# Hybrid layer: gMLP, top-k sparse attention, memory attention, gated merge, projection

A Trainium2 kernel in Tile, and a series of changes to it. Each change is traced through the code, then its result is given.

Every product with a streamed weight matrix splits its fp32 operands into a high and a low float32r part and sums three matmuls in PSUM, with weights streamed through the `raw`, `whi` and `wlo` tiles of `wpool` and, in the Strassen-type products, through `hold` tiles as well. Side work such as attention, gating and transposes is written as generators in a FIFO, `tasks`, which `pump` and `finish` advance between matmul groups. The wide gate projections and the output projection use Strassen-type block products, whose block sums are made on VectorE. Pools are opened and closed in stages over the same SBUF, and Tile derives semaphores, slot releases and read/write order from the order in which the code traces the instructions.

## The inputs

The reference program's inputs, by name, type and shape:

~~~text
x: float32 [1, 512, 2048]
mem: float32 [1, 256, 2048]
positions: int32 [1, 512]
norm_gain: float32 [1, 2048]
w_in: float32 [1, 2048, 14928]
gmlp_ln_gain: float32 [1, 1024]
gmlp_ln_bias: float32 [1, 1024]
spatial_w: float32 [1, 8, 128, 128]
spatial_b: float32 [1, 8, 128]
w_branch_a: float32 [1, 1024, 2048]
q_norm_gain: float32 [1, 128]
k_norm_gain: float32 [1, 128]
idx_k_ln_gain: float32 [1, 64]
idx_k_ln_bias: float32 [1, 64]
w_branch_b: float32 [1, 1024, 2048]
mem_norm_gain: float32 [1, 2048]
w_mem_kv: float32 [1, 2048, 2048]
mem_q_norm_gain: float32 [1, 256]
mem_k_norm_gain: float32 [1, 256]
w_branch_m: float32 [1, 1024, 2048]
w_out: float32 [1, 2048, 2048]
~~~

## The kernel

This version passes the check below. Parts that the changes do not touch are left out, as marked.

~~~python
from collections import deque
from contextlib import ExitStack
import concourse.bass as bass
import concourse.tile as tile
from concourse import mybir
from concourse.masks import make_identity
from concourse._compat import with_exitstack
F32 = mybir.dt.float32
F32R = mybir.dt.float32r
BF16 = mybir.dt.bfloat16
I32 = mybir.dt.int32
AF = mybir.ActivationFunctionType
OP = mybir.AluOpType
AX = mybir.AxisListType
P = 128
D = 2048
T = 512
NT = T // P
KT = D // P
MEM = 256
EPS = 1e-6
TOPK = 128
WARM = 8
OPERANDS_AFTER = 88
FILL = -3.0e38
NEG = -1.0e30
O_AU, O_AV, O_AZ = 0, 1024, 2048
O_BQ, O_BK = 3072, 4096
O_BZ = 4608
O_IQ, O_IK = 5632, 6656
O_MQ, O_MZ = 6736, 7760
O_GA, O_GB, O_GM = 8784, 10832, 12880
D_IN = 14928
INV_FREQ = [
# ... lines 35 to 40 left out
    def __init__(self, tiles):
        self.tiles = tiles
    def __getitem__(self, key):
        p, k, c = key
        return self.tiles[k // 8][p, k % 8, c]
@with_exitstack
def hybrid_block(ctx: ExitStack, tc: tile.TileContext, a, out):
    nc = tc.nc
    V, S, G, PE, SP = nc.vector, nc.scalar, nc.gpsimd, nc.tensor, nc.sync
    pool = lambda name, bufs, **k: ctx.enter_context(tc.tile_pool(name=name, bufs=bufs, **k))
# ... lines 51 to 53 left out
    pool("operands_at", 1).tile([P, OPERANDS_AFTER], F32, name="operands_at")
    wpool = pool("wpool", 3)
    pools = {}
    def opened(*names_bufs, **k):
        stack = ExitStack()
        for name, bufs in names_bufs:
            space = {"space": bass.MemoryType.PSUM} if name.startswith("ps_") else {}
            pools[name] = stack.enter_context(tc.tile_pool(name=name, bufs=bufs, reuse_waits="tile", **space))
        return stack
    def big8(shape, dt=F32):
        return pools["big"].tile(shape, dt, tag="b8", name="b8",
                                 padded_shape=[P, 2048] if len(shape) == 2 else None)
    def big16(name, shape=(P, 8, T)):
        return pools["hpool"].tile(list(shape), F32R, tag="b16", name=name)
    def mid2(shape, dt=F32):
        return pools["mid"].tile(shape, dt, tag="s2", name="s2")
    def acc_bank():
        return pools["ps_acc"].tile([P, 512], F32, tag="acc", name="acc")
    def aux_bank():
        return pools["ps_aux"].tile([P, 512], F32, tag="aux", name="aux")
    stage_h = opened(("hpool", 4))
    stage = opened(("ypool", 1), ("big", 7), ("mid", 4), ("ps_acc", 4), ("ps_aux", 4))
    tasks = deque()
    def submit(gen):
        tasks.append(gen)
        return gen
    credit = [0]
    def pump(budget):
        credit[0] += budget
        while credit[0] > 0 and tasks:
            try:
                credit[0] -= next(tasks[0])
            except StopIteration:
                tasks.popleft()
        if not tasks:
            credit[0] = 0
    def finish(gen):
        while gen in tasks:
            credit[0] = 0
            pump(1)
    ident = const.tile([P, P], F32, name="ident")
    make_identity(nc, ident)
    def row_bcast(name, src, n, eng=G):
        t = const.tile([P, n], F32, name=name)
        eng.dma_start(t, src.partition_broadcast(P) if src.ndim == 1 else src.to_broadcast([P, n]))
        return t
    CK = 2
    def split(hi, lo, src):
        S.copy(hi, src)
        V.tensor_tensor(lo, src, hi.bitcast(F32), op=OP.subtract)
    def split_pair(raw, width=512):
        hi = wpool.tile([P, CK, 512], F32R, tag="whi", name="whi", bufs=3)
        lo = wpool.tile([P, CK, 512], F32R, tag="wlo", name="wlo", bufs=3)
        split(hi[:, :, :width], lo[:, :, :width], raw[:, :, :width])
        return hi, lo
    def chunks(w, c0, width, ktiles, with_load=None):
        wv = w.rearrange("(k p) c -> p k c", p=P)
        for k0 in range(0, ktiles, CK):
            raw = wpool.tile([P, CK, 512], F32, tag="raw", name="raw", bufs=4)
            if with_load:
                with_load(k0)
            for kk in range(CK) if with_load and k0 == 0 else (slice(0, CK),):
                k = k0 + kk if kk in range(CK) else slice(k0, k0 + CK)
                SP.dma_start(raw[:, kk, :width], wv[:, k, c0:c0 + width])
            hi, lo = split_pair(raw, width)
            for kk in range(CK):
                yield k0 + kk, hi[:, kk, :], lo[:, kk, :]
    def three(ps, lh, ll, rh, rl, first, last, **k):
        PE.matmul(ps, lhsT=lh, rhs=rh, start=first, stop=False, **k)
        PE.matmul(ps, lhsT=lh, rhs=rl, start=False, stop=False, **k)
        PE.matmul(ps, lhsT=ll, rhs=rh, start=False, stop=last, **k)
    def token_major(w, c0, act, ktiles, toks, width=512, budget=1900, make=None, with_load=None):
        ah, al = act
        ps = [acc_bank() for _ in toks]
        for k, hi, lo in chunks(w, c0, width, ktiles, with_load):
            if make:
                make(k)
            for i, t in enumerate(toks):
                ts = slice(t * P, (t + 1) * P)
                three(ps[i][:, :width], ah[:, k, ts], al[:, k, ts], hi[:, :width], lo[:, :width],
                      k == 0, k == ktiles - 1)
            pump(budget)
        return ps
    def feature_major(w, c0, act, ktiles, width=512, budget=1900):
        ah, al = act
        fs = [(f, min(P, width - f)) for f in range(0, width, P)]
        ps = [acc_bank() for _ in fs]
        for k, hi, lo in chunks(w, c0, width, ktiles):
            for i, (f, m) in enumerate(fs):
                PE.matmul(ps[i][:m], lhsT=hi[:, f:f + m], rhs=ah[:, k, :], start=(k == 0), stop=False)
                PE.matmul(ps[i][:m], lhsT=hi[:, f:f + m], rhs=al[:, k, :], start=False, stop=False)
                PE.matmul(ps[i][:m], lhsT=lo[:, f:f + m], rhs=ah[:, k, :], start=False, stop=(k == ktiles - 1))
            pump(budget)
        return ps
    def new_y():
        return (pools["ypool"].tile([P, 8, T], F32R, tag="yh", name="yh"), pools["ypool"].tile([P, 8, T], F32R, tag="yl", name="yl"))
    def turned(pair, src, c0):
        pt = aux_bank()
        for t in range(NT):
            PE.transpose(pt[:, t * P:(t + 1) * P], src[:, t, c0:c0 + P], ident)
        split(pair[0], pair[1], pt)
    def staggered(items, *stages):
        states = [list(it) for it in items]
        for i in range(len(states) + len(stages) - 1):
            for n in (0, *range(len(stages) - 1, 0, -1)):
                if 0 <= i - n < len(states):
                    yield stages[n](*states[i - n])
    def rstd(sums, n, scale, wide=False):
        if wide:
            t, r, u = mid2([P, n]), mid2([P, n]), mid2([P, n])
        else:
            t, r, u = (tiny.tile([P, n], F32, name=m, bufs=2) for m in ("rs_t", "rs_r", "rs_u"))
# ... lines 166 to 173 left out
    mTh = pools["ypool"].tile([P, KT, MEM], F32R, tag="yh", name="mTh")
    mTl = pools["ypool"].tile([P, KT, MEM], F32R, tag="yl", name="mTl")
    hT = hTh, hTl = tuple(Halves([big16(f"hT{n}") for kh in range(2)]) for n in "hl")
    w_in = a["w_in"]
    ones = const.tile([P, P], F32, name="ones")
    V.memset(ones, 1.0)
    warm = tiny.tile([P, 1], F32, name="warm", bufs=1)
# ... lines 181 to 184 left out
    mem_g = const.tile([P, KT], F32, name="mem_g")
    S.dma_start(mem_g, a["mem_norm_gain"])
    x_g = const.tile([P, KT], F32, name="x_g")
    S.dma_start(x_g, a["norm_gain"])
    score_all = const.tile([P, 9 * P], F32, name="score")
# ... lines 190 to 192 left out
    def mem_load(k):
        SP.dma_start(mem_raw[k // 8][:, k % 8:k % 8 + CK, :], a["mem"][:, k:k + CK, :])
    def mem_tile(k):
        m = mem_raw[k // 8][:, k % 8, :]
        S.activation(mTh[:, k, :], m, AF.Copy, scale=mem_g[:, k:k + 1])
        V.scalar_tensor_tensor(mTl[:, k, :], m, mem_g[:, k:k + 1], mTh[:, k, :].bitcast(F32),
                               op0=OP.mult, op1=OP.subtract)
        sq = mid2([P, MEM])
        G.tensor_tensor(sq, m, m, op=OP.mult)
        G.tensor_tensor(mem_sq, mem_sq, sq, op=OP.add)
    xs, x_sum, x_rb = [], [], []
    def x_squares():
        xs.extend(big8([P, 4, T]) for _ in range(4))
        x_sum.append(mid2([P, T]))
    def x_pair(k0):
        SP.dma_start(xs[k0 // 4][:, k0 % 4:k0 % 4 + 2, :], a["xT"][:, k0:k0 + 2, :])
        for k in (k0, k0 + 1):
            x = xs[k // 4][:, k % 4, :]
            sq = mid2([P, T]) if k else x_sum[0]
            S.activation(sq, x, AF.Square)
            if k:
                V.tensor_tensor(x_sum[0], x_sum[0], sq, op=OP.add)
    def x_scale():
        ss = aux_bank()
        PE.matmul(ss, lhsT=ones, rhs=x_sum[0], start=True, stop=True)
        x_rb.append(rstd(ss, T, 1.0 / D, wide=True))
    def x_tile(k):
        x = xs[k // 4][:, k % 4, :]
        V.scalar_tensor_tensor(x, x, x_g[:, k:k + 1], x_rb[0], op0=OP.mult, op1=OP.mult)
        split(hTh[:, k, :], hTl[:, k, :], x)
    inv = const.tile([P, 16], F32, name="inv")
    cc = const.tile([P, NT, 32], F32, name="cc")
    sn = const.tile([P, NT, 32], F32, name="sn")
    cc8 = const.tile([P, NT, 16], F32, name="cc8")
    sn8 = const.tile([P, NT, 16], F32, name="sn8")
    def rope_tables():
# ... lines 229 to 231 left out
        pos_i = const.tile([P, NT], I32, name="pos_i")
        SP.dma_start(pos_i, a["positions"].rearrange("b (t p) -> p (b t)", p=P), allow_slow_non_contiguous=True)
        pos = const.tile([P, NT], F32, name="pos")
        V.tensor_copy(pos, pos_i)
        ang = const.tile([P, NT, 16], F32, name="ang")
        kq = const.tile([P, NT, 16], F32, name="kq")
# ... lines 238 to 259 left out
    def rope(q, c, s, half, toks):
        n, h = q.shape[1], q.shape[2]
        sh = [P, n, h, half]
        tmp = mid2([P, n, h, 2 * half])
        bc = lambda x, lo: x[:, toks, None, lo:lo + half].to_broadcast(sh)
        V.tensor_tensor(tmp[:, :, :, 0:half], q[:, :, :, half:2 * half], bc(s, 0), op=OP.mult)
        V.tensor_tensor(tmp[:, :, :, half:], q[:, :, :, 0:half], bc(s, half), op=OP.mult)
        for o in (0, half):
            V.tensor_tensor(q[:, :, :, o:o + half], q[:, :, :, o:o + half], bc(c, o), op=OP.mult)
        V.tensor_tensor(q[:, :, :, 0:2 * half], q[:, :, :, 0:2 * half], tmp, op=OP.add)
    def head_norm(q, gain):
        n, h, d = q.shape[1:]
        ss = tiny.tile([P, n * h], F32, name="hn_ss")
# ... lines 273 to 288 left out
    def mem_scales():
        pt = aux_bank()
        for m in range(2):
            PE.matmul(pt[:, m:m + 1], lhsT=mem_sq[:, m * P:(m + 1) * P], rhs=ones[:, 0:1], start=True, stop=True)
        mem_r.append(rstd(pt[:, 0:2], 2, 1.0 / D))
    def mem_out(cg, ps):
        for m in range(2):
            scale = mem_r[0][:, m:m + 1]
            if cg < 2:
                S.activation(km[:, m, cg * 512:(cg + 1) * 512], ps[m], AF.Copy, scale=scale)
                continue
            if m == 0:
                vmx[cg - 2] = big8([P, 2, 2, 512], F32R)
            hi, lo = vmx[cg - 2][:, 0, m, :], vmx[cg - 2][:, 1, m, :]
            S.activation(hi, ps[m], AF.Copy, scale=scale)
            V.scalar_tensor_tensor(lo, ps[m], scale, hi.bitcast(F32), op0=OP.mult, op1=OP.subtract)
    def mem_evac(k):
        if k == 6:
            mem_scales()
            mem_out(0, mem_ps[0])
            x_squares()
        if k in (6, 9, 12):
            x_pair((k - 6) // 3 * 2)
    def x_pairs(k):
        if k % 3 == 0 and k < 15:
            x_pair(6 + k // 3 * 2)
    def late_scale(k):
        if k == 4:
            x_scale()
    hooks = (mem_tile, mem_evac, x_pairs, late_scale)
    mem_ps = []
    for cg in range(4):
        mem_ps.append(token_major(w_kv, cg * 512, mT, KT, (0, 1), budget=700, make=hooks[cg],
                                  with_load=None if cg else mem_load))
        if cg == 0:
            qg = row_bcast("qg", a["q_norm_gain"], P)
            kg = row_bcast("kg", a["k_norm_gain"], P)
# ... lines 326 to 328 left out
            ikb = row_bcast("ikb", a["idx_k_ln_bias"], 64)
        else:
            mem_out(cg, mem_ps[cg])
    y = new_y()
    kmx = [None, None]
    def mem_keys():
# ... lines 335 to 337 left out
        for g in range(2):
            kmx[g] = big8([P, 2, 4, MEM], F32R)
            for hd in range(0, 4, 2):
                pt = aux_bank().rearrange("p (a b) -> p a b", b=MEM)
# ... lines 342 to 348 left out
    iw = const.tile([P, NT, 16], F32, name="iw")
    bias_all = const.tile([P, 10 * P], BF16, name="bias")
    SC_AT = (None, 0, 2 * P, 5 * P)
    def packed(t, b, lead=0):
        o = 0 if b == 0 else SC_AT[b] + lead
        return t[:, o:o + (b + 1) * P]
    score = [None] + [packed(score_all, b) for b in range(1, NT)]
    bias = [packed(bias_all, b, P) for b in range(NT)]
    MQW = 368
    mem_q = [None, None]
    def run_of_queries(n, **kw):
        ps = token_major(w_in, O_IK + n * MQW, hT, KT, range(NT), width=MQW, **kw)
        for g in range(2):
# ... lines 362 to 365 left out
            if mem_q[g] is None:
                mem_q[g] = big8([P, NT, 512])
            at = lo - (O_MQ - O_IK) - g * 512
            for t in range(NT):
                S.copy(mem_q[g][:, t, at:at + hi - lo], ps[t][:, lo - n * MQW:hi - n * MQW])
        return ps
    def idx_keys(kx):
        x = kx[:, :, 0:64]
        st = tiny.tile([P, NT], F32, name="ik_s")
# ... lines 375 to 393 left out
    def idx_queries(g, q):
        rope(q.rearrange("p t (h d) -> p t h d", d=64), cc8, sn8, 8, slice(1, NT))
        yield 1500
        for half in range(2):
# ... lines 398 to 411 left out
            for b in range(1, NT):
                n = (b + 1) * P
                sc = score[b]
                for hh in range(4):
                    h = g * 8 + half * 4 + hh
                    pl = aux_bank()
                    qb = qT[:, hh, (b - 1) * P:b * P]
                    PE.matmul(pl[:, :n], lhsT=qb, rhs=ikh[:, :n], start=True, stop=False)
                    PE.matmul(pl[:, :n], lhsT=qb, rhs=ikl[:, :n], start=False, stop=True)
                    rel = mid2([P, T])
                    S.activation(rel[:, :n], pl[:, :n], AF.Relu)
                    w = iw[:, b, h:h + 1]
                    if h == 0:
                        V.tensor_scalar(sc, rel[:, :n], w, None, op0=OP.mult)
                    else:
                        V.scalar_tensor_tensor(sc, rel[:, :n], w, sc, op0=OP.mult, op1=OP.add)
                    yield 600
    submit(rope_tables())
    ps = run_of_queries(0, make=x_tile, budget=300)
    kx = mid2([P, NT, P])
    for t in range(NT):
        V.tensor_copy(kx[:, t, 0:64], ps[t][:, 0:64])
        V.tensor_scalar(iw[:, t, :], ps[t][:, 64:80], 0.03125, None, op0=OP.mult)
    submit(idx_keys(kx))
    mem_k = submit(mem_keys())
    for g in range(2):
        ps = token_major(w_in, O_IQ + g * 512, hT, KT, (1, 2, 3), budget=1200)
        q = big8([P, 3, 512])
        for i in range(3):
            S.copy(q[:, i, :], ps[i])
        submit(idx_queries(g, q))
    def causal(ap):
        G.affine_select(out=ap, in_=ap, pattern=[[-1, P]], compare_op=OP.is_ge, fill=NEG, base=0,
                        channel_multiplier=1)
    def top_k():
        G.memset(bias[0], 0.0)
        causal(bias[0])
        m8 = const.tile([P, 3, 8], F32, name="m8")
# ... lines 450 to 459 left out
        for b in range(1, NT):
            V.tensor_scalar(bias[b], score[b], FILL, NEG, op0=OP.not_equal, op1=OP.mult)
            causal(bias[b][:, b * P:(b + 1) * P])
            yield 500
    topk = submit(top_k())
    mem_qT = [(y[0][:, 4:8, :], y[1][:, 4:8, :]), None]
    def mem_queries(g, q):
        yield from head_norm(q.rearrange("p t (h d) -> p t h d", d=256), mqg)
        if g:
            mem_qT[g] = (big8([P, 4, T], F32R), big8([P, 4, T], F32R))
        for hd in range(4):
            turned((mem_qT[g][0][:, hd, :], mem_qT[g][1][:, hd, :]), q, hd * P)
            yield 700
    def mem_attention(g, zs, y):
# ... lines 474 to 476 left out
        def weights(t):
# ... lines 478 to 484 left out
            st = tiny.tile([P, 3, 2], F32, name="ma_st")
# ... lines 486 to 494 left out
        def turn(t):
            pr = prs.pop(t)
            if t % 2 == 0:
                pTs[t // 2] = big8([P, 2, 4, 2 * P], F32R)
            pT = pTs[t // 2]
            pt = aux_bank().rearrange("p (a b) -> p a b", b=P)
            for j in range(4):
                PE.transpose(pt[:, j, :], pr[:, j // 2, (j % 2) * P:(j % 2 + 1) * P], ident)
            ts = slice((t % 2) * P, (t % 2 + 1) * P)
            split(pT[:, 0, :, ts], pT[:, 1, :, ts], pt)
            return 700
# ... lines 506 to 522 left out
        yield from staggered([(t,) for t in range(NT)], weights, turn, values)
    finish(mem_k)
    for g in range(2):
        run_of_queries(g + 1, budget=1300)
        submit(mem_queries(g, mem_q[g]))
        ps = feature_major(w_in, O_MZ + g * 512, hT, KT)
        zs = big8([P, 4, T])
        for f in range(4):
            S.activation(zs[:, f, :], ps[f], AF.Silu)
        last = submit(mem_attention(g, zs, y))
    made_m = last
    ps = token_major(w_in, O_BK, hT, KT, range(NT))
    finish(made_m)
    y_kept = {}
    def keep_y(name, y):
        y_kept[name] = dram.tile([2, P, 8, T], F32, name="y_" + name)
        for n in range(2):
            for f in (0, 4):
                G.dma_start(y_kept[name][n, :, f:f + 4, :], y[n][:, f:f + 4, :].bitcast(F32))
    keep_y("m", y)
    k_raw = big8([P, NT, 256])
    kTx = big8([P, 2, 2, T], F32R)
    vx = big8([P, 2, NT, 256], F32R)
    for t in range(NT):
        S.copy(k_raw[:, t, :], ps[t][:, 0:256])
        split(vx[:, 0, t, :], vx[:, 1, t, :], ps[t][:, 256:512])
    def keys():
        k = k_raw.rearrange("p t (h d) -> p t h d", d=P)
        yield from head_norm(k, kg)
        rope(k, cc, sn, 16, slice(0, NT))
        yield 900
        for h in range(2):
            turned((kTx[:, 0, h, :], kTx[:, 1, h, :]), k_raw, h * P)
            yield 700
    submit(keys())
    def sparse_queries(q):
        qh = q.rearrange("p t (h d) -> p t h d", d=P)
        yield from head_norm(qh, qg)
        rope(qh, cc, sn, 16, slice(0, NT))
        yield 1800
    def sparse_attention(n, q, zs, y):
        for h0 in range(0, 4, 2):
            qT = big8([P, 2, 2, T], F32R)
            for h in range(2):
                turned((qT[:, 0, h, :], qT[:, 1, h, :]), q, (h0 + h) * P)
                yield 700
            pT = big8([P, 2, NT, 2, P], F32R)
            prs = {}
            def weights(b, h):
# ... lines 572 to 575 left out
                three(pl[:, :wide], qT[:, 0, h, bs], qT[:, 1, h, bs], kTx[:, 0, n, :wide], kTx[:, 1, n, :wide],
                      True, True)
                pr = prs[b, h] = mid2([P, T])
                st = tiny.tile([P, 4], F32, name="sa_st")
# ... lines 580 to 586 left out
            def turn(b, h):
                pr = prs.pop((b, h))
                pt = aux_bank().rearrange("p (a c) -> p a c", c=P)
                for j in range(b + 1):
                    PE.transpose(pt[:, j, :], pr[:, j * P:(j + 1) * P], ident)
                split(pT[:, 0, :b + 1, h, :], pT[:, 1, :b + 1, h, :], pt[:, :b + 1, :])
                return 1.1 * (b + 1) * P + 70
# ... lines 594 to 606 left out
            yield from staggered([(b, h) for b in range(NT) for h in range(2)], weights, turn, values)
    finish(topk)
    y = new_y()
    for n in range(2):
        ps = token_major(w_in, O_BQ + n * 512, hT, KT, range(NT))
        q = big8([P, NT, 512])
        for t in range(NT):
            S.copy(q[:, t, :], ps[t])
        submit(sparse_queries(q))
        ps = feature_major(w_in, O_BZ + n * 512, hT, KT)
        zs = big8([P, 4, T])
        for f in range(4):
            S.activation(zs[:, f, :], ps[f], AF.Silu)
        last = submit(sparse_attention(n, q, zs, y))
    made_b = last
    kept = {name: dram.tile([P, NT, n], F32, name="kept_" + name)
            for name, n in (("u", 1024), ("v", 1024), ("z", 1024), ("m", D), ("b", D), ("a", D))}
    ps = token_major(w_in, O_AU, hT, KT, range(NT), budget=2400)
    u = big8([P, NT, 512])
    for t in range(NT):
        S.activation(u[:, t, :], ps[t], AF.Gelu_apprx_tanh)
    G.dma_start(kept["u"][:, :, 0:512], u)
    finish(made_b)
    keep_y("b", y)
    stage.close()
    stage_s = opened(("big", 6), ("ps_aux", 2), ("ps_xyz", 3))
    stage = opened(("hold", 4), ("ev", 4))
    half = lambda t, kh, th: t.tiles[kh][:, :, th * 256:th * 256 + 256]
    ops = {"A11": (half(hTh, 0, 0), half(hTl, 0, 0)), "A12": (half(hTh, 1, 0), half(hTl, 1, 0)),
           "A22": (half(hTh, 1, 1), half(hTl, 1, 1)), "S1": (half(hTh, 0, 1), half(hTl, 0, 1))}
    for name in ("S2", "S3", "N4"):
        ops[name] = tuple(pools["big"].tile([P, 8, 256], F32R, tag="b8", name=name + n) for n in "hl")
    def bank():
        return pools["ps_xyz"].tile([P, 2, 512], F32, tag="xyz", name="xyz")
    def ev():
        return pools["ev"].tile([P, 2, 512], F32, tag="ev", name="ev")
    def held(tag):
        return pools["hold"].tile([P, CK, 512], F32, tag=tag, name=tag)
    s1_raw = [ev(), ev()]
    quad = lambda t: t.rearrange("p a c -> p (a c)").rearrange("p (k c) -> p k c", c=256)
    def block_sums():
        for j in (0, 4):
            raw = []
            for i, (kh, th) in enumerate(((0, 0), (1, 0), (0, 1), (1, 1))):
                raw.append(quad(held("ab"[i // 2])))
                hi, lo = (half(t, kh, th)[:, j:j + 4, :].bitcast(F32) for t in hT)
                V.tensor_tensor(raw[i], hi, lo, op=OP.add)
                yield 1220
            a11, a12, a21, a22 = raw
            s1 = quad(s1_raw[j // 4])
            V.tensor_tensor(s1, a21, a22, op=OP.subtract)
            V.tensor_tensor(a21, a11, a21, op=OP.subtract)
            yield 2440
            V.tensor_tensor(a11, s1, a11, op=OP.subtract)
            V.tensor_tensor(a12, a12, a11, op=OP.add)
            yield 2440
            for name, t in (("S3", a21), ("S2", a11), ("N4", a12)):
                split(ops[name][0][:, j:j + 4, :], ops[name][1][:, j:j + 4, :], t)
                yield 1220
    def place_s1():
        for j in (0, 4):
            split(ops["S1"][0][:, j:j + 4, :], ops["S1"][1][:, j:j + 4, :], quad(s1_raw[j // 4]))
    summed = submit(block_sums())
    ps = [bank(), bank()]
    for k, hi, lo in chunks(w_in, O_AU + 512, 512, KT):
        for t in range(NT):
            ts = slice(t * P, (t + 1) * P)
            three(ps[t // 2][:, t % 2, :], hTh[:, k, ts], hTl[:, k, ts], hi, lo, k == 0, k == KT - 1)
        pump(0 if k < 2 else 2500)
    finish(summed)
    for th in range(2):
        o = ev()
        S.activation(o, ps[th], AF.Gelu_apprx_tanh)
        G.dma_start(kept["u"][:, 2 * th:2 * th + 2, 512:1024], o)
    pairs = range(0, 8, CK)
    def block_product(op, ps, operand, onto=False, budget=None):
        ah, al = op
        for k in pairs:
            hi, lo = operand(k)
            for kk in range(CK):
                for t in range(2):
                    ts = slice(t * P, (t + 1) * P)
                    three(ps[:, t, :], ah[:, k + kk, ts], al[:, k + kk, ts], hi[:, kk, :], lo[:, kk, :],
                          k + kk == 0 and not onto, k + kk == 7, skip_group_check=onto)
            if budget:
                pump(budget)
    def strassen(w, c0, finished, placing=None, after={}):
        wv = w.rearrange("(k p) c -> p k c", p=P)
        def load(to, kh, ch, k):
            SP.dma_start(to, wv[:, kh * 8 + k:kh * 8 + k + CK, c0 + ch * 512:c0 + ch * 512 + 512])
            return to
        def passing(kh, ch, k):
            return load(wpool.tile([P, CK, 512], F32, tag="raw", name="raw", bufs=4), kh, ch, k)
        def add(to, x):
            V.tensor_tensor(to, to, x, op=OP.add)
        def product(name, *args, **k):
            block_product(ops[name], *args, **k)
            if name in after:
                after[name]()
        va, vb = {}, {}
        def b11(k):
            va[k] = load(held("a"), 0, 0, k)
            parts = split_pair(va[k])
            vb[k] = load(held("b"), 0, 1, k)
            add(va[k], vb[k])
            if k == 8 - CK and placing:
                placing()
            return parts
        def b11_12(k):
            c = passing(1, 1, k)
            parts = split_pair(va[k])
            add(va[k], c)
            return parts
        def b11_12_22(k):
            c = passing(1, 1, k)
            parts = split_pair(va[k])
            add(vb[k], c)
            return parts
        def b21(k):
            c = passing(1, 0, k)
            parts = split_pair(c)
            add(va[k], c)
            return parts
        x = bank()
        product("A11", x, b11)
        e1 = ev()
        S.copy(e1, x)
        z = bank()
        product("S1", z, b11_12)
        y = bank()
        product("S2", y, b11_12_22)
        e2 = ev()
        V.tensor_tensor(e2, y, e1, op=OP.add)
        product("A12", x, b21, onto=True)
        finished(0, 0, None, x)
        product("S3", y, lambda k: split_pair(vb[k]), onto=True)
        V.tensor_tensor(e1, y, e1, op=OP.add)
        x = bank()
        e3 = ev()
        V.tensor_tensor(e3, z, e1, op=OP.subtract)
        finished(1, 512, e3)
        product("A22", x, lambda k: split_pair(va[k]))
        V.tensor_tensor(e1, x, e1, op=OP.add)
        finished(1, 0, e1)
        product("N4", z, lambda k: split_pair(passing(1, 1, k)), onto=True)
        V.tensor_tensor(e2, z, e2, op=OP.subtract)
        finished(0, 512, e2)
    def kept_as(kept, func):
        def finished(th, col, t, psum=None):
            o = ev() if t is None else t
            S.activation(o, t if psum is None else psum, func)
            G.dma_start(kept[:, 2 * th:2 * th + 2, col:col + 512], o)
        return finished
    y_of, sgs, uvz, lnp = {}, {}, {}, []
    def y_load(name):
        y_of[name] = tuple(big16(f"y{name}{n}") for n in range(2))
        for n in range(2):
            for f in (0, 4):
                G.dma_start(y_of[name][n][:, f:f + 4, :].bitcast(F32), y_kept[name][n, :, f:f + 4, :])
    def gate_load(name, cg):
        sgs[name, cg] = big8([P, 4, T])
        G.dma_start(sgs[name, cg], kept[name][:, :, cg * 512:(cg + 1) * 512])
    def factors_load(c, new):
        uvz[c] = two = new(), new()
        for t, i, name in ((two[0], 0, "v"), (two[1], 0, "u"), (two[1], 1, "z")):
            G.dma_start(t[:, i, :], kept[name][:, c, :])
    wide8 = lambda: big8([P, 2, 1024])
    def after_s3():
        gate_load("m", 0)
        factors_load(0, wide8)
        lnp.append(wide8())
        for i, name in enumerate(("gain", "bias")):
            G.dma_start(lnp[0][:, i, :], a["gmlp_ln_" + name].partition_broadcast(P))
    wsT = score_all[:, :8 * P].rearrange("p (g t) -> p g t", t=P)
    SP.dma_start(wsT, a["spatial_w"])
    G.affine_select(out=wsT, in_=wsT, pattern=[[0, 8], [1, P]], compare_op=OP.is_ge, fill=0.0, base=0,
                    channel_multiplier=-1)
    sb = tiny.tile([P, 8], F32, name="sb", bufs=1)
    SP.dma_start(sb, a["spatial_b"])
    last_unit = {"S1": lambda: y_load("m"), "S3": after_s3, "A22": lambda: y_load("b")}
    for name, c0, n, func in (("v", O_AV, 1024, AF.Gelu_apprx_tanh), ("z", O_AZ, 1024, AF.Silu),
                              ("m", O_GM, D, AF.Sigmoid), ("b", O_GB, D, AF.Sigmoid), ("a", O_GA, D, AF.Sigmoid)):
        for c in range(0, n, 1024):
            strassen(w_in, c0 + c, kept_as(kept[name][:, :, c:c + 1024], func), place_s1 if name == "v" else None,
                     last_unit if name == "a" and c else {})
    stage.close()
    stage = opened(("cpool", 1))
    y_of["a"] = tuple(pools["cpool"].tile([P, 8, T], F32R, tag=f"ya{n}", name=f"ya{n}") for n in range(2))
    odd8 = lambda: pools["cpool"].tile([P, 2, 1024], F32, tag="odd", name="odd", bufs=2)
    factors_load(1, odd8)
    def gating():
        for c in range(NT):
            vo, uz = uvz.pop(c)
            u, v, o = uz[:, 0, :], vo[:, 0, :], vo[:, 1, :]
            bs = tiny.tile([P, 2, 6], F32, name="bn_s")
            mv = tiny.tile([P, 2], F32, name="bn_a")
            for g in range(2):
                V.bn_stats(bs[:, g, :], v[:, g * 512:(g + 1) * 512])
            V.bn_aggr(mv, bs)
            yield 1700
            r = rstd(mv[:, 1:2], 1, 1.0)
            yield 500
            V.scalar_tensor_tensor(v, v, mv[:, 0:1], lnp[0][:, 0, :], op0=OP.subtract, op1=OP.mult)
            yield 1200
            V.scalar_tensor_tensor(v, v, r, lnp[0][:, 1, :], op0=OP.mult, op1=OP.add)
            yield 1200
            V.tensor_tensor(u, u, uz[:, 1, :], op=OP.mult)
            yield 1200
            for g2 in range(2):
                pg = aux_bank()
                for j in range(4):
                    g = g2 * 4 + j
                    cs = slice(g * P, (g + 1) * P)
                    PE.matmul(pg[:, j * P:(j + 1) * P], lhsT=wsT[:, g, :], rhs=v[:, cs], start=True, stop=True)
                for j in range(4):
                    g = g2 * 4 + j
                    cs = slice(g * P, (g + 1) * P)
                    V.scalar_tensor_tensor(o[:, cs], pg[:, j * P:(j + 1) * P], sb[:, g:g + 1], u[:, cs],
                                           op0=OP.add, op1=OP.mult)
                yield 1200
            for g2 in range(2):
                pt = aux_bank()
                for j in range(4):
                    g = g2 * 4 + j
                    PE.transpose(pt[:, j * P:(j + 1) * P], o[:, g * P:(g + 1) * P], ident)
                pt = pt.rearrange("p (f t) -> p f t", t=P)
                ts = slice(c * P, (c + 1) * P)
                split(y_of["a"][0][:, g2 * 4:g2 * 4 + 4, ts], y_of["a"][1][:, g2 * 4:g2 * 4 + 4, ts], pt)
                yield 1200
            if c + 2 < NT:
                factors_load(c + 2, odd8 if c else wide8)
                yield 3000
    merged, accs = {}, {}
    def turned_out(cg):
        merged[cg] = big8([P, 4, T])
        for f in range(4):
            pt = aux_bank()
            for t in range(NT):
                PE.transpose(pt[:, t * P:(t + 1) * P], accs[cg][:, t, f * P:(f + 1) * P], ident)
            S.copy(merged[cg][:, f, :], pt)
            yield 800
    gops, s2_raw, n4_raw = {}, [], []
    def block_of(name, new):
        gops[name] = new()
    def sixteen(name):
        t = big16(name, (P, 2, 8, 256))
        gops[name] = (t[:, 0], t[:, 1])
    def quarter(name, j):
        th = int(name[1]) - 1
        return merged[int(name[2]) * 2 - 2 + j][:, :, th * 256:th * 256 + 256]
    def into(name, j, src):
        hi, lo = (t[:, j * 4:j * 4 + 4, :] for t in gops[name])
        split(hi, lo, src)
    def left_half():
        sixteen("A11")
        sixteen("S3")
        for j in range(2):
            a11, a21 = quarter("a11", j), quarter("a21", j)
            into("A11", j, a11)
            yield 1220
            s3 = odd8()[:, 0, :].rearrange("p (k c) -> p k c", c=256)
            V.tensor_tensor(s3, a11, a21, op=OP.subtract)
            into("S3", j, s3)
            yield 2440
    def right_half(j):
        a11, a21, a12, a22 = (quarter(n, j) for n in ("a11", "a21", "a12", "a22"))
        s1, s2, n4 = quad(ev()), quad(held("a")), quad(ev())
        s2_raw.append(s2)
        n4_raw.append(n4)
        V.tensor_tensor(s1, a21, a22, op=OP.subtract)
        if j == 0:
            gops["S1"] = tuple(pools["big"].tile([P, 8, 256], F32R, tag="b8", name=f"gS1{n}") for n in "hl")
        into("S1", j, s1)
        yield 2440
        V.tensor_tensor(s2, s1, a11, op=OP.subtract)
        V.tensor_tensor(n4, a12, s2, op=OP.add)
        yield 2440
        if j == 0:
            sixteen("A12")
            sixteen("A22")
        into("A12", j, a12)
        into("A22", j, a22)
        yield 2440
    def right_parts():
        for name, raw in (("S2", s2_raw), ("N4", n4_raw)):
            gops[name] = tuple(pools["big"].tile([P, 8, 256], F32R, tag="b8", name=f"g{name}{n}") for n in "hl")
            for j in range(2):
                into(name, j, raw[j])
                yield 1220
    made = None
    for name, cg in [(name, cg) for first in (0, 2) for name in "mba" for cg in (first, first + 1)]:
        if (name, cg) not in sgs:
            gate_load(name, cg)
        if name == "a" and made in tasks:
            finish(made)
        sg = sgs.pop((name, cg))
        ah, al = y_of[name]
        ps = [bank(), bank()]
        for k, hi, lo in chunks(a["w_branch_" + name], cg * 512, 512, 8):
            for t in range(NT):
                ts = slice(t * P, (t + 1) * P)
                three(ps[t // 2][:, t % 2, :], ah[:, k, ts], al[:, k, ts], hi, lo, k == 0, k == 7)
            pump(1900)
        if made is None:
            made = submit(gating())
        for th in range(2):
            ts = slice(2 * th, 2 * th + 2)
            V.tensor_tensor(sg[:, ts, :], sg[:, ts, :], ps[th], op=OP.mult)
            if name != "m":
                V.tensor_tensor(accs[cg][:, ts, :], accs[cg][:, ts, :], sg[:, ts, :], op=OP.add)
        if name == "m":
            accs[cg] = sg
        if name == "b" and cg == 3:
            left = submit(left_half())
        if name == "a":
            turning = submit(turned_out(cg))
    finish(left)
    stage.close()
    stage = opened(("hold", 4), ("ev", 4))
    w_out = a["w_out"]
    def output_unit(c0, first):
        wv = w_out.rearrange("(k p) c -> p k c", p=P)
        def load(to, kh, ch, k):
            SP.dma_start(to, wv[:, kh * 8 + k:kh * 8 + k + CK, c0 + ch * 512:c0 + ch * 512 + 512])
            return to
        def passing(kh, ch, k):
            return load(wpool.tile([P, CK, 512], F32, tag="raw", name="raw", bufs=4), kh, ch, k)
        def add(to, x):
            V.tensor_tensor(to, to, x, op=OP.add)
        def x_part(th, col):
            xr = score_all[:, :1024].rearrange("p (t c) -> p t c", c=512)
            G.dma_start(xr, a["x"].rearrange("(t p) c -> p t c", p=P)[:, 2 * th:2 * th + 2, c0 + col:c0 + col + 512])
            return xr
        def store(th, col, t, ts=slice(0, 2)):
            SP.dma_start(out.rearrange("(t p) c -> p t c", p=P)[:, 2 * th:2 * th + 2, c0 + col:c0 + col + 512][:, ts],
                         t[:, ts])
        va, vb = {}, {}
        def b12_22(k):
            vb[k] = load(held("b"), 0, 1, k)
            add(vb[k], passing(1, 1, k))
            return split_pair(vb[k])
        def b11_12(k):
            va[k] = load(held("a"), 0, 0, k)
            add(va[k], passing(0, 1, k))
            return split_pair(va[k])
        def b11_12_22(k):
            add(va[k], passing(1, 1, k))
            return split_pair(va[k])
        def b21(k):
            c = passing(1, 0, k)
            parts = split_pair(c)
            add(va[k], c)
            return parts
        bud = 1300 if first else None
        xr = x_part(0, 0)
        x = bank()
        block_product(gops["A11"], x, lambda k: split_pair(passing(0, 0, k)), budget=bud)
        e1 = ev()
        S.copy(e1, x)
        y = bank()
        block_product(gops["S3"], y, b12_22, budget=bud)
        e7 = ev()
        S.copy(e7, y)
        if first:
            finish(halves)
            parts = submit(right_parts())
        z = bank()
        block_product(gops["S1"], z, b11_12, budget=bud)
        if first:
            finish(parts)
        block_product(gops["S2"], y, b11_12_22, onto=True)
        add_to = lambda o, p, q, op: V.tensor_tensor(o, p, q, op=op)
        add_to(e1, y, e1, OP.add)
        e3 = ev()
        add_to(e3, z, e1, OP.subtract)
        add_to(e7, e1, e7, OP.subtract)
        block_product(gops["A12"], x, b21, onto=True)
        add_to(xr, x, xr, OP.add)
        store(0, 0, xr)
        xr = x_part(1, 512)
        add_to(e3, e3, xr, OP.add)
        store(1, 512, e3)
        xr = x_part(1, 0)
        x = bank()
        add_to(xr, xr, e1, OP.add)
        block_product(gops["A22"], x, lambda k: split_pair(va[k]))
        add_to(xr, x, xr, OP.add)
        store(1, 0, xr)
        xr = x_part(0, 512)
        add_to(e7, e7, xr, OP.subtract)
        block_product(gops["N4"], z, lambda k: split_pair(passing(1, 1, k)), onto=True)
        for t in range(2):
            add_to(e7[:, t], z[:, t], e7[:, t], OP.subtract)
            store(0, 512, e7, slice(t, t + 1))
    submit(right_half(0))
    halves = submit(right_half(1))
    output_unit(0, True)
    output_unit(1024, False)
    stage.close()
    stage_s.close()
    stage_h.close()
_INS = ["x", "mem", "positions", "norm_gain", "w_in", "gmlp_ln_gain", "gmlp_ln_bias", "spatial_w", "spatial_b",
        "w_branch_a", "q_norm_gain", "k_norm_gain", "idx_k_ln_gain", "idx_k_ln_bias", "w_branch_b",
        "mem_norm_gain", "w_mem_kv", "mem_q_norm_gain", "mem_k_norm_gain", "w_branch_m", "w_out"]
def laid_out(inputs):
    import numpy as np
    arrays = {n: np.asarray(inputs[n]) if n == "positions" else np.asarray(inputs[n])[0] for n in _INS}
    tiles_first = lambda m: m.T.reshape(KT, P, -1).transpose(1, 0, 2)
    arrays["xT"] = tiles_first(arrays["x"])
    arrays["mem"] = tiles_first(arrays["mem"])
    for n in ("norm_gain", "mem_norm_gain"):
        arrays[n] = arrays[n].reshape(KT, P).T
    arrays["spatial_w"] = arrays["spatial_w"].transpose(2, 0, 1)
    arrays["spatial_b"] = arrays["spatial_b"].T
    return {n: np.ascontiguousarray(arr) for n, arr in arrays.items()}
def kernel(**inputs):
    import concourse.bacc as bacc
    from concourse.bass_utils import run_bass_kernel_spmd
    nc = bacc.Bacc("TRN2", target_bir_lowering=False, num_devices=1, dynamic_dma_scratch_size=4096)
    arrays = laid_out(inputs)
    args = {n: nc.dram_tensor(n, arr.shape, mybir.dt.from_np(arr.dtype), kind="ExternalInput").ap()
            for n, arr in arrays.items()}
    out = nc.dram_tensor("out", (T, D), F32, kind="ExternalOutput").ap()
    with tile.TileContext(nc) as tc:
        hybrid_block(tc, args, out)
    r = run_bass_kernel_spmd(nc, [arrays], core_ids=[0])
    return r.results[0]["out"][None]
~~~

## The check

Each version is built for the chip and then run in the instruction-level simulator with its race detector on. The run must end, and the outputs must be finite and agree with the reference within bounds. A version can fail by a data race (a PSUM bank conflict among them), a semaphore race, a deadlock, NaN or inf, wrong values, a read of memory that it has not written, or a refusal by the build. The simulator fills memory that was never written with NaN and refuses most reads of bytes that still belong to an earlier tile. Tile gives a tile its slot at its first write; tiles of one tag take their slots in the order in which the code first writes them, while other ready work may be reordered; a deadlock over slots is found when the kernel is built.

## Change 1, to the kernel above

This one passes the check and is taken as given; a later change starts from it.

~~~diff
--- before.py
+++ after.py
@@ -774,7 +774,7 @@
     def after_s3():
         gate_load("m", 0)
         factors_load(0, wide8)
-        lnp.append(wide8())
+        lnp.append(big8([P, 2, 1024]))
         for i, name in enumerate(("gain", "bias")):
             G.dma_start(lnp[0][:, i, :], a["gmlp_ln_" + name].partition_broadcast(P))
     wsT = score_all[:, :8 * P].rearrange("p (g t) -> p g t", t=P)
~~~

## Change 2, on top of change 1

~~~diff
--- before.py
+++ after.py
@@ -767,10 +767,10 @@
         sgs[name, cg] = big8([P, 4, T])
         G.dma_start(sgs[name, cg], kept[name][:, :, cg * 512:(cg + 1) * 512])
     def factors_load(c, new):
-        uvz[c] = two = new(), new()
+        uvz[c] = two = new()
         for t, i, name in ((two[0], 0, "v"), (two[1], 0, "u"), (two[1], 1, "z")):
             G.dma_start(t[:, i, :], kept[name][:, c, :])
-    wide8 = lambda: big8([P, 2, 1024])
+    wide8 = lambda: (big8([P, 2, 1024]), big8([P, 2, 1024]))
     def after_s3():
         gate_load("m", 0)
         factors_load(0, wide8)
@@ -792,8 +792,9 @@
     stage.close()
     stage = opened(("cpool", 1))
     y_of["a"] = tuple(pools["cpool"].tile([P, 8, T], F32R, tag=f"ya{n}", name=f"ya{n}") for n in range(2))
-    odd8 = lambda: pools["cpool"].tile([P, 2, 1024], F32, tag="odd", name="odd", bufs=2)
-    factors_load(1, odd8)
+    odd8 = lambda tag="odd1": pools["cpool"].tile([P, 2, 1024], F32, tag=tag, name=tag)
+    odd_two = lambda: (odd8("odd0"), odd8("odd1"))
+    factors_load(1, odd_two)
     def gating():
         for c in range(NT):
             vo, uz = uvz.pop(c)
@@ -834,7 +835,7 @@
                 split(y_of["a"][0][:, g2 * 4:g2 * 4 + 4, ts], y_of["a"][1][:, g2 * 4:g2 * 4 + 4, ts], pt)
                 yield 1200
             if c + 2 < NT:
-                factors_load(c + 2, odd8 if c else wide8)
+                factors_load(c + 2, odd_two if c else wide8)
                 yield 3000
     merged, accs = {}, {}
     def turned_out(cg):
@@ -845,9 +846,9 @@
                 PE.transpose(pt[:, t * P:(t + 1) * P], accs[cg][:, t, f * P:(f + 1) * P], ident)
             S.copy(merged[cg][:, f, :], pt)
             yield 800
-    gops, s2_raw, n4_raw = {}, [], []
-    def block_of(name, new):
-        gops[name] = new()
+    gops, raws, s1_first = {}, {"S2": [], "N4": []}, []
+    def eighth(name):
+        gops[name] = tuple(pools["big"].tile([P, 8, 256], F32R, tag="b8", name=f"g{name}{n}") for n in "hl")
     def sixteen(name):
         t = big16(name, (P, 2, 8, 256))
         gops[name] = (t[:, 0], t[:, 1])
@@ -864,20 +865,22 @@
             a11, a21 = quarter("a11", j), quarter("a21", j)
             into("A11", j, a11)
             yield 1220
-            s3 = odd8()[:, 0, :].rearrange("p (k c) -> p k c", c=256)
+            s3 = quad(odd8("odd1")[:, 0:1, :])
             V.tensor_tensor(s3, a11, a21, op=OP.subtract)
             into("S3", j, s3)
             yield 2440
-    def right_half(j):
+    def right_half(j, s1, s2, n4):
         a11, a21, a12, a22 = (quarter(n, j) for n in ("a11", "a21", "a12", "a22"))
-        s1, s2, n4 = quad(ev()), quad(held("a")), quad(ev())
-        s2_raw.append(s2)
-        n4_raw.append(n4)
+        raws["S2"].append(s2)
+        raws["N4"].append(n4)
         V.tensor_tensor(s1, a21, a22, op=OP.subtract)
         if j == 0:
-            gops["S1"] = tuple(pools["big"].tile([P, 8, 256], F32R, tag="b8", name=f"gS1{n}") for n in "hl")
-        into("S1", j, s1)
-        yield 2440
+            s1_first.append(s1)
+        else:
+            eighth("S1")
+            for i, t in enumerate((s1_first[0], s1)):
+                into("S1", i, t)
+                yield 1220
         V.tensor_tensor(s2, s1, a11, op=OP.subtract)
         V.tensor_tensor(n4, a12, s2, op=OP.add)
         yield 2440
@@ -887,12 +890,11 @@
         into("A12", j, a12)
         into("A22", j, a22)
         yield 2440
-    def right_parts():
-        for name, raw in (("S2", s2_raw), ("N4", n4_raw)):
-            gops[name] = tuple(pools["big"].tile([P, 8, 256], F32R, tag="b8", name=f"g{name}{n}") for n in "hl")
-            for j in range(2):
-                into(name, j, raw[j])
-                yield 1220
+    def parts_of(name):
+        eighth(name)
+        for j in range(2):
+            into(name, j, raws[name][j])
+            yield 1220
     made = None
     for name, cg in [(name, cg) for first in (0, 2) for name in "mba" for cg in (first, first + 1)]:
         if (name, cg) not in sgs:
@@ -920,9 +922,12 @@
             left = submit(left_half())
         if name == "a":
             turning = submit(turned_out(cg))
-    finish(left)
+            if cg == 2:
+                kept_sums = odd8("odd0")
+                submit(right_half(0, quad(kept_sums[:, 0:1]), quad(kept_sums[:, 1:2]),
+                                  score_all[:, :1024].rearrange("p (k c) -> p k c", c=256)))
     stage.close()
-    stage = opened(("hold", 4), ("ev", 4))
+    stage = opened(("ev", 4), ("hold", 4))
     w_out = a["w_out"]
     def output_unit(c0, first):
         wv = w_out.rearrange("(k p) c -> p k c", p=P)
@@ -958,28 +963,28 @@
             add(va[k], c)
             return parts
         bud = 1300 if first else None
-        xr = x_part(0, 0)
         x = bank()
         block_product(gops["A11"], x, lambda k: split_pair(passing(0, 0, k)), budget=bud)
         e1 = ev()
         S.copy(e1, x)
         y = bank()
         block_product(gops["S3"], y, b12_22, budget=bud)
+        if first:
+            finish(submit(parts_of("S2")))
+            n4_made = submit(parts_of("N4"))
         e7 = ev()
         S.copy(e7, y)
-        if first:
-            finish(halves)
-            parts = submit(right_parts())
         z = bank()
         block_product(gops["S1"], z, b11_12, budget=bud)
+        block_product(gops["S2"], y, b11_12_22, onto=True, budget=bud)
         if first:
-            finish(parts)
-        block_product(gops["S2"], y, b11_12_22, onto=True)
+            finish(n4_made)
         add_to = lambda o, p, q, op: V.tensor_tensor(o, p, q, op=op)
         add_to(e1, y, e1, OP.add)
         e3 = ev()
         add_to(e3, z, e1, OP.subtract)
         add_to(e7, e1, e7, OP.subtract)
+        xr = x_part(0, 0)
         block_product(gops["A12"], x, b21, onto=True)
         add_to(xr, x, xr, OP.add)
         store(0, 0, xr)
@@ -998,8 +1003,7 @@
         for t in range(2):
             add_to(e7[:, t], z[:, t], e7[:, t], OP.subtract)
             store(0, 512, e7, slice(t, t + 1))
-    submit(right_half(0))
-    halves = submit(right_half(1))
+    halves = submit(right_half(1, *(quad(ev()) for _ in range(3))))
     output_unit(0, True)
     output_unit(1024, False)
     stage.close()
~~~

The change splits the odd tag into odd0 and odd1, starts right_half(0) inside the branch loop with its sums in kept_sums and score_all, and reorders the output stage around it. Two things are to be checked: whether held("b") slots over kept_sums can be freed without a circular wait, and whether score_all keeps the first N4 sums until parts_of("N4") has read them.

`kept_sums` is first written by `right_half(0)`, which is pumped during ("a", 3). That loop grants 8 × 1900 = 15200, against 4 × 800 for `turned_out(2)` and 2 × 2440 for `right_half(0)`, so `merged[0]` and `merged[2]` have their last reads there. Two readers of `kept_sums` remain: `into("S1", 0)` in `right_half(1)` and `into("S2", 0)` in `parts_of("S2")`. They write "b8" tiles only, and six slots hold `merged[1]`, `merged[3]`, two S1 and two S2 operands once `turned_out(3)` has read `accs[3]`. Neither reader takes a "hold" or "ev" tile, and Tile may run them ahead of the `b12_22` loads. A `held("b")` slot over `kept_sums`, or any other "hold" or "ev" slot that lies there, therefore waits in one direction only.

`score_all[:, :1024]` is last read as `wsT` by `gating`, which `finish(made)` ends before the first "a" product. `right_half(0)` then writes its N4 sums there. In the first unit, the first `x_part` call stands after `finish(n4_made)`, so Tile holds that DMA behind both reads of `into("N4", 0)`, and the sums stay intact.

Verdict: it passes the check.

Result: the version passed the check.

## Change 3, on top of change 2

~~~diff
--- before.py
+++ after.py
@@ -963,6 +963,7 @@
             add(va[k], c)
             return parts
         bud = 1300 if first else None
+        xr = x_part(0, 0)
         x = bank()
         block_product(gops["A11"], x, lambda k: split_pair(passing(0, 0, k)), budget=bud)
         e1 = ev()
~~~

The change adds an x_part(0, 0) call at the start of output_unit's products and leaves the later x_part(0, 0) call in place. Two things are to be checked: whether score_all[:, :1024] still holds the first N4 sums when parts_of("N4") reads them, and whether xr holds the rows of x for (0, 0) when add_to(xr, x, xr, OP.add) reads it.

`right_half(0)` gets `score_all[:, :1024].rearrange("p (k c) -> p k c", c=256)` as `n4` and stores that view in `raws["N4"]`. It is traced during ("a", 3), where 8 × 1900 credits cover the 8080 of `turned_out(2)` and itself. `output_unit(0, True)` then starts with the added `xr = x_part(0, 0)`, a DMA of x into the same 1024 columns. `parts_of("N4")` is submitted only after the S3 product. Tile follows code order: the DMA waits for the sums to be written, and the reads of `into("N4", 0, ...)` wait for the DMA. There is no race, but k-tiles 0 to 3 of `gops["N4"]` are split from rows of x instead of the sums.

The later `x_part(0, 0)` stands after `finish(n4_made)` and loads the same rows again before `add_to(xr, x, xr, OP.add)`, so that block is right.

The spoiled operand enters `z` in the N4 product and leaves through `store(0, 512, e7, ...)`. Both units reuse it, so rows 0 to 255 are wrong in columns 512 to 1023 and 1536 to 2047.

Verdict: it gives wrong values.

Result: the version gave wrong values.

~~~text
output 0 (1, 512, 2048): relative error 4.943e-01 (under 2e-2 is asked for); farthest at (0, 247, 1713): 569.0303955078125 for -387.4872131347656
~~~

## Change 4, on top of change 2

~~~diff
--- before.py
+++ after.py
@@ -865,7 +865,7 @@
             a11, a21 = quarter("a11", j), quarter("a21", j)
             into("A11", j, a11)
             yield 1220
-            s3 = quad(odd8("odd1")[:, 0:1, :])
+            s3 = quad(odd8("odd0")[:, 0:1, :])
             V.tensor_tensor(s3, a11, a21, op=OP.subtract)
             into("S3", j, s3)
             yield 2440
~~~

The change allocates left_half's s3 tiles under the tag odd0 in place of odd1. Two things are to be checked: whether both s3 tiles are written and fully read in the single odd0 slot before kept_sums is first written there, and whether the tiles of the next stage that lie over odd0 and odd1 can get their slots without a circular wait.

`cpool` is opened with one buffer, so tag "odd0" has one slot. Its tiles are first written in this order: the "v" rows for c = 1 and c = 3, the two `s3` tiles, then `kept_sums`. `gating` is finished before the first "a" product. `left_half` costs 2 × (1220 + 2440) = 7320 and is pumped during ("a", 2), which grants 15200; `right_half(0)` follows in the FIFO during ("a", 3). Each `s3` is read only by the two instructions of `into("S3", j, s3)`, whose target took a "b16" slot that the finished "m" products gave up. Each tile thus ends before the next takes the slot, `kept_sums` last.

In the next stage, tiles over `odd1` wait only for the reads of "u" and "z" for c = 3, done in `gating`. Tiles over `odd0` wait for `kept_sums`, whose remaining readers are `into("S1", 0)` and `into("S2", 0)`. Those write four "b8" tiles beside `merged[1]` and `merged[3]`, six slots in all, and need no "ev" or "hold" tile. No wait leads back.

Verdict: it passes the check.

Result: the version passed the check.
